# A change to a kernel

A Trainium2 kernel in raw Bass. Each change is traced through the code before it is run; then its result is given, and at the end why.

## The inputs

From the reference program:

~~~python
D_MODEL = 1024
BATCH = 1
SEQ = 512
DEPTH = 1
DEC_BATCH = 8
DEC_SEQ = 8
PAST_LEN = 1024
PAGE_SIZE = 128
HEAD_DIM = 64
N_Q_HEADS = 8
N_KV_HEADS = 2
GQA_GROUP = N_Q_HEADS // N_KV_HEADS
ATTN_WIDTH = N_Q_HEADS * HEAD_DIM
WINDOW = 128
ATTN_BLOCK = WINDOW
ROPE_THETA = 10000.0
N_GMLP_HEADS = 8
GMLP_HEAD_DIM = 64
GMLP_WIDTH = N_GMLP_HEADS * GMLP_HEAD_DIM
CHUNK = 128
MIX_WIDTH = ATTN_WIDTH + GMLP_WIDTH
Q_END = ATTN_WIDTH
K_END = Q_END + N_KV_HEADS * HEAD_DIM
V_END = K_END + N_KV_HEADS * HEAD_DIM
GU_END = V_END + GMLP_WIDTH
IN_WIDTH = GU_END + GMLP_WIDTH
N_MEM = 256
MEM_HEADS = 4
MEM_HEAD_DIM = 64
MEM_WIDTH = MEM_HEADS * MEM_HEAD_DIM
PEER_HEADS = 8
N_KEYS = 128
N_EXPERTS = N_KEYS * N_KEYS
PEER_TOPK = 16
D_KEY = 256
D_HALF = D_KEY // 2
PEER_BLOCK = 128
EPS = 1e-6
NEG_INF = -1e30
kernel_name = 'hymba_swa_sgu_peer_decode_step'
~~~

The reference program's inputs, by name, type and shape:

~~~text
x_prompt: float32 [1, 512, 1024]
x_sample: float32 [8, 8, 1024]
mem_prompt: float32 [1, 256, 1024]
cache_swa_k: float32 [1, 8, 128, 2, 64]
cache_swa_v: float32 [1, 8, 128, 2, 64]
cache_mem_k: float32 [1, 8, 256, 4, 64]
cache_mem_v: float32 [1, 8, 256, 4, 64]
g_mix: float32 [1, 1024]
w_in: float32 [1, 1024, 1792]
attn_sinks: float32 [1, 8]
g_sgu: float32 [1, 8, 64]
w_spatial: float32 [1, 8, 128, 128]
b_spatial: float32 [1, 8, 128]
g_attn_out: float32 [1, 512]
g_gmlp_out: float32 [1, 512]
w_out: float32 [1, 1024, 1024]
g_cross: float32 [1, 1024]
g_mem: float32 [1, 1024]
w_cq: float32 [1, 1024, 256]
w_mk: float32 [1, 1024, 256]
w_mv: float32 [1, 1024, 256]
w_co: float32 [1, 256, 1024]
g_ffn: float32 [1, 1024]
w_peer_q: float32 [1, 1024, 2048]
peer_sub_keys: float32 [1, 8, 2, 128, 128]
peer_u: float32 [1, 16384, 1024]
peer_v: float32 [1, 16384, 1024]
g_final: float32 [1024]
~~~

## The kernel

This version passes the check below. Parts that the changes do not touch are left out, as marked.

~~~python
from contextlib import ExitStack
import numpy as np
import concourse.bass as bass
from concourse import mybir
F32 = mybir.dt.float32
BF16 = mybir.dt.bfloat16
U32 = mybir.dt.uint32
ALU = mybir.AluOpType
ACT = mybir.ActivationFunctionType
AX_X = mybir.AxisListType.X
P = 128
D = 1024
KD = D // P
TILES = 5
NTOK = TILES * P
SAMPLES, SAMPLE_LEN = 8, 8
NS = SAMPLES * SAMPLE_LEN
PAST = 1024
HD = 64
HEADS, KV, GROUP = 8, 2, 4
NMEM = 256
MHEADS = 4
PHEADS, NKEYS, TOPK = 8, 128, 16
EPS = 1e-6
NEG = -1e30
LOWEST = -3.4028235e38
BLOCKS = 4 + 4 * PHEADS
SLOT_PHASES = ((0, (0, 1, 2, 3, 4)), (10, (0, 1, 2, 3, 4, 5)), (30, (0, 1, 2, 3, 4, 5, 7)),
               (140, (0, 1, 2, 3, 4, 5)), (270, tuple(range(9))))
WCO_BACK = 200
ROW = 2 * D
DIAGS = 6
HALF = 64
INW = 1792
CHUNKS = ((0, 512), (512, 768), (768, 1280), (1280, 1792))
ORDER = (1, 0, 2, 3, 4)
W_ORDER = [0, 4, 3, 2, 6, 1, 5, 7]
NTH = [ORDER.index(t) + 1 for t in range(TILES)]
def shape_tables():
# ... lines 40 to 44 left out
    t["eps"] = np.full((P, 1), EPS)
    t["iota"] = np.broadcast_to(np.arange(TOPK), (P, TOPK))
    seq, head, tok = r // 32, (r // 8) % 4, r % 8
    t["headsel"] = (head[:, None] == np.arange(4)[None]) * 1.0
# ... lines 49 to 71 left out
def laid_out(x):
# ... lines 73 to 87 left out
    t["gains"] = np.concatenate(cols + [bias, np.tile(bias[0:8], (16, 1))], axis=1)
# ... lines 89 to 94 left out
def hybrid_step(nc, I, O):
    ctx = ExitStack()
    with ctx:
        def sb(name, n, dt=F32):
            return ctx.enter_context(nc.sbuf_tensor(name, [P, n], dt))
        def sem(name):
            return ctx.enter_context(nc.semaphore(name))
        x_res = sb("x_res", TILES * D)
        A = sb("A", 16384)
        R = sb("R", 30272)
        ident = sb("ident", P)
        band = sb("band", 2 * P)
        eps = sb("eps", 1)
        iota = sb("iota", TOPK)
        headsel = sb("headsel", 4)
        gather = sb("gather", 2 * P)
# ... lines 111 to 116 left out
        ps = ctx.enter_context(nc.psum_tensor("ps", [P, 8 * 512], F32))
        def bank(n, w=512):
            return ps[:, n * 512:n * 512 + w]
        def v3(ap, a):
            return ap.rearrange("p (a b) -> p a b", a=a)
        def xr(t):
            return x_res[:, t * D:(t + 1) * D]
        LO, HI, ALL = slice(0, HALF), slice(HALF, P), slice(0, P)
        BOTH = v3(bank(7), 2)
        NEXT = v3(bank(6), 2)
        def quarter(n):
            return bank(7 - n // 2)[:, n % 2 * 256:(n % 2 + 1) * 256]
        def attn_rows(t):
            return LO if t == 0 else ALL
        def gate_rows(t):
            return HI if t == 0 else ALL
        def width(t):
            return NS if t == 0 else P
# ... lines 135 to 142 left out
        def w_pq(h):
            n = W_ORDER.index(h)
            return v3(A[:, n * ROW:(n + 1) * ROW], KD)
# ... lines 146 to 158 left out
        PROJ = (8192, 12288, 13952, 15616, 8192)
        def q_rows(t):
            return R[:, PROJ[t]:PROJ[t] + 512]
        def k_rows(t):
            return R[:, PROJ[t] + 512:PROJ[t] + 640]
        def v_rows_of(t):
            a = 8832 if t == 0 else 27904 + (t - 1) * P
            return R[:, a:a + P]
        def gu_rows(t):
            a = PROJ[t] + (768 if t in (0, 4) else 640)
            return R[:, a:a + 512]
        def gv_rows(t):
            a = PROJ[t] + (1280 if t in (0, 4) else 1152)
            return R[:, a:a + 512]
# ... lines 173 to 186 left out
        def M(t):
            a = 19456 + (t - 2) * D
            return v3(R[:, a:a + D], KD)
        w_cq2 = v3(R[:, 20480:22528], KD)
        def xn(t):
            a = 22528 + t % 2 * D
            return R[:, a:a + D]
# ... lines 194 to 198 left out
        def tile_T(t):
            return T0 if t == 0 else T1 if t == 1 else M(t)
        def qT_of(t):
            return qT_one if t == 1 else M(t)[:, 0:4]
        def expert_T(t):
            return T0 if t == 0 else T1 if t % 2 else M(2)
        mkT = v3(R[:, 26112:26624], 2)
        OU = R[:, 26624:27136]
# ... lines 207 to 212 left out
        def kT_of(t):
            return kT0 if t == 0 else R[:, 27392 + (t - 1) * P:27392 + t * P]
        def qcT(t):
            a = 27136 if t == 1 else 27392 + (t - 2) * 256
            return v3(R[:, a:a + 256], 2)
# ... lines 218 to 279 left out
        h_std, h_rows, h_tr, h_T = (sem(n) for n in ("h_std", "h_rows", "h_tr", "h_T"))
        n_std, n_rows, n_tr, n_T = (sem(n) for n in ("n_std", "n_rows", "n_tr", "n_T"))
        p_std, p_rows, p_tr, p_T, p_q, p_qo = (sem(n) for n in ("p_std", "p_rows", "p_tr", "p_T", "p_q", "p_qo"))
        wo_done, x1_out = sem("wo_done"), sem("x1_out")
# ... lines 284 to 294 left out
        pq_q, pq_qo, pq_t, pq_to, pq_s, pq_so = (sem(n) for n in ("pq_q", "pq_qo", "pq_t", "pq_to", "pq_s", "pq_so"))
        best_ready, gexp_ready, idx_ready = sem("best_ready"), sem("gexp_ready"), sem("idx_ready")
        landed = [sem(f"landed{i}") for i in range(len(slots))]
        gate_ready = sem("gate_ready")
        u_used, v_used = sem("u_used"), sem("v_used")
        gelu_ready, coef_ready, diag_ready, acc_added = (
            sem(n) for n in ("gelu_ready", "coef_ready", "diag_ready", "acc_added"))
        fin_std, fin_y = sem("fin_std"), sem("fin_y")
        block = ctx.enter_context(nc.Block())
        G_MIX, G_MEM, G_MRG, G_CRS = range(4)
        def chain_of(eng, s):
            state = [0]
            def count(ins):
                ins.then_inc(s, 1)
                state[0] += 1
            def hold():
                eng.wait_ge(s, state[0])
            def chain(ins):
                count(ins)
                hold()
            return chain, count, hold
        def tile_of(b):
            return (b + 4) // 8
        def tile_end(t):
            return TOPK * (8 * t + 4)
        def starts_tile(b):
            return b == 0 or b % 8 == 4
        def slot_table():
            last = {}
            for g in range(BLOCKS * TOPK):
                held = max((p for p in SLOT_PHASES if p[0] <= g), key=lambda p: p[0])[1]
                n = min(held, key=lambda i: (last.get(i, -1), held.index(i)))
                last[n] = g
                yield n
        slot_of = list(slot_table())
        def arrivals(g):
            return 16 * slot_of[:g + 1].count(slot_of[g])
        def held_by(g):
            return max((e for e in range(g) if slot_of[e] == slot_of[g]), default=None)
        PREP_AT = {1: -1, 2: 122, 3: 204, 4: 236}
        QUERY_AT = {1: 5, 2: 134, 3: 212, 4: 244}
        CROSS_AT = {1: 8, 2: 138, 3: 216, 4: 248}
        FFN_AT = {1: 28, 2: 158, 3: 237, 4: 16 * 23 + 2}
        UNIT_AT = (22, 29, 36, 43, 50, 57)
        OUT_AT = (75, 79, 83, 89, 93, 97, 103, 107, 111, 117, 121, 125)
        def query_at(s):
            return (s - 2) * TOPK + (8 if s in (4, 12) else 0)
        def query_steps(g):
            return [(s, g - query_at(s)) for s in range(BLOCKS) if 0 <= g - query_at(s) < 2 * TOPK]
        def units():
            return ((2 + u // 2, u % 2, u, at) for u, at in enumerate(UNIT_AT))
        def heads_in(r):
            return (2 * r, 2 * r + 1, 4 + 2 * r, 5 + 2 * r)
        def out_tile(n):
            return 2 + n % 3 if n < 9 else (2, 3, 4)[n - 9]
        def x1_ready(t):
            return 8 + t
        PIECES = ((LO, LO, 0, 0), (HI, HI, 1, 0), (LO, HI, 0, 1), (HI, LO, 1, 1))
        FINAL_SLOT = {18: 0, 19: 1, 21: 2, 29: 3}
        @block.sync
        def _(sp):
            def load(dst, src, s):
                sp.dma_start(dst, src).then_inc(s, 16)
            load(gains[:, :], I["gains"][:, :], ld_gains)
            for i in range(2):
                k = slice(4 * i, 4 * i + 4)
                load(mem_T[:, k], v3(I["memT"][:, :], KD)[:, k], ld_memT[i])
                load(w_mkv[:, k], v3(I["w_mkv"][:, :], KD)[:, k], ld_wmkv[i])
            def load_xT(t):
                src = I["x_sampleT"] if t == 0 else I["x_promptT"][:, (t - 1) * D:t * D]
                load(tile_T(t), v3(src, KD), ld_xT[t])
            def load_win(c):
                a, b = CHUNKS[c]
                load(w_in[c], v3(I["w_in"][:, KD * a:KD * b], KD), ld_win[c])
            def load_wpq(h):
                n = W_ORDER.index(h)
                load(w_pq(h), v3(I["w_pq"][:, n * ROW:(n + 1) * ROW], KD), ld_wpq[h % 4])
            load_xT(1)
            load_win(0)
            load(eps[:, :], I["tab_eps"][:, :], ld_tab)
            load(xr(1), I["x_prompt"][0, 0:P, :], ld_x[1])
            load(rot, v3(I["tab_rot"][:, :], TILES), ld_rot)
            for c in range(1, 4):
                load_win(c)
            load_xT(0)
            flat = I["x_sample"].rearrange("a b d -> (a b) d")
            load(xr(0)[LO], flat, ld_x[0])
            load(xr(0)[HI], flat, ld_x[0])
# ... lines 383 to 475 left out
        def _(pool):
            def small(dst, src):
                pool.dma_start(dst, src).then_inc(ld_small, 16)
# ... lines 479 to 481 left out
            pool.memset(q_bd, 0.0).then_inc(qbd_zero, 1)
            for b in range(BLOCKS):
                pool.wait_ge(idx_ready, b + 1)
                for k in range(TOPK):
                    g = b * TOPK + k
                    if held_by(g) is not None:
                        pool.wait_ge(v_used, held_by(g) + 1)
# ... lines 489 to 505 left out
        def _(act):
# ... lines 507 to 509 left out
            def mem_norm():
                act.wait_ge(ld_mem, 16)
                for j in range(2):
                    count(act.activation(junk[j], mem_x[:, j, :], ACT.Square, accum_out=ss_m[:, j:j + 1]))
                hold()
                act.activation(ss_m, ss_m, ACT.Sqrt, bias=eps[:, 0:1], scale=1.0 / D).then_inc(m_std, 1)
            def mix_norm(t):
                act.wait_ge(ld_x[t], 16 if t in (1, 2) else 32)
                chain(act.activation(junk[0], xr(t), ACT.Square, accum_out=ss_x[:, t:t + 1]))
                act.activation(ss_x[:, t:t + 1], ss_x[:, t:t + 1], ACT.Sqrt, bias=eps[:, 0:1], scale=1.0 / D)\
                   .then_inc(x_std, 1)
            def mem_out(j):
                act.wait_ge(mkv_done, j + 1)
                act.wait_ge(m_rstd, 1)
                act.activation(mk[:, j, :], bank(4 + j)[:, 0:256], ACT.Copy, scale=rs_m[:, j:j + 1]).then_inc(mkv_out, 1)
                act.activation(mv[:, j, :], bank(4 + j)[:, 256:512], ACT.Copy, scale=rs_m[:, j:j + 1]).then_inc(mkv_out, 1)
            def gates_out(t):
                act.wait_ge(pgu_done, NTH[t])
                if t == ORDER[0]:
                    act.wait_ge(mkv_done, 2)
                act.wait_ge(x_rstd, NTH[t])
                r = gate_rows(t)
                act.activation(gu_rows(t)[r], bank(2)[r], ACT.Gelu, scale=rs_x[r, t:t + 1]).then_inc(gu_out, 1)
# ... lines 533 to 541 left out
            def gating_std(t):
                act.wait_ge(gv_ssq, t + 1)
                r = gate_rows(t)
                act.activation(gv_ss[r], gv_ss[r], ACT.Sqrt, bias=eps[r, 0:1], scale=1.0 / HD).then_inc(gv_std, 1)
            def qkT_evac(t):
                act.wait_ge(qkT_done, t + 1)
                if t == 0:
                    act.activation(kT0, bank(4)[:, 256:256 + NS], ACT.Copy).then_inc(qkT_out, 1)
                    act.activation(qT_s, v3(bank(4)[:, 0:256], 4), ACT.Copy).then_inc(qkT_out, 1)
                else:
                    act.activation(kT_of(t), bank(6)[:, 0:P], ACT.Copy).then_inc(qkT_out, 1)
                    act.activation(qT_of(t), v3(bank(4), 4), ACT.Copy).then_inc(qkT_out, 1)
            def half_norm(t):
                act.wait_ge(sgu_out, t + 1)
                chain(act.activation(gv_rows(t), gu_rows(t), ACT.Square, accum_out=ss_g[:, t:t + 1]))
                act.activation(ss_g[:, t:t + 1], ss_g[:, t:t + 1], ACT.Sqrt, bias=eps[:, 0:1], scale=1.0 / 512)\
                   .then_inc(h_std, 1)
            def row_norm(t, to, done, n_ss):
                r = attn_rows(t)
                chain(act.activation(to[r], xr(t)[r], ACT.Square, accum_out=n_ss[r, t:t + 1]))
                act.activation(n_ss[r, t:t + 1], n_ss[r, t:t + 1], ACT.Sqrt, bias=eps[r, 0:1], scale=1.0 / D)\
                   .then_inc(done, 1)
# ... lines 564 to 636 left out
            act.activation(T0, v3(bank(7), KD), ACT.Copy).then_inc(f_out, 1)
            half_norm(4)
            act.wait_ge(attn_out, 2)
            chain(act.activation(pT_one.rearrange("p a b -> p (a b)")[:, 0:512], o_one, ACT.Square,
                                 accum_out=ss_a[:, 1:2]))
            act.activation(ss_a[:, 1:2], ss_a[:, 1:2], ACT.Sqrt, bias=eps[:, 0:1], scale=1.0 / 512).then_inc(n_std, 1)
            def queries_out(s):
                act.wait_ge(pq_q, s + 1)
                act.activation(q_sb, bank(4)[:, 0:256], ACT.Copy).then_inc(pq_qo, 1)
            def queriesT_out(s):
                act.wait_ge(pq_t, s + 1)
                act.activation(qT_sb, v3(bank(5)[:, 0:256], 2), ACT.Copy).then_inc(pq_to, 1)
            def scores_out(s):
                act.wait_ge(pq_s, s + 1)
                if s > 0:
                    act.wait_ge(best_ready, s)
                act.activation(ss, v3(bank(5)[:, 256:512], 2), ACT.Copy).then_inc(pq_so, 1)
            def gates(s, m):
                act.wait_ge(best_ready, s + 1)
                act.activation(gate[:, m, :], bestv, ACT.Exp, bias=negtop, accum_out=esum).then_inc(gexp_ready, 1)
            queries_out(0)
            queriesT_out(0)
            scores_out(0)
            act.wait_ge(gvn_out, TILES)
            act.activation(mv_l, mv, ACT.Copy).then_inc(mv_moved, 1)
            gates(0, 0)
            def prep(t, step):
                if step == 0:
                    act.wait_ge(*((x1_out, 2) if t == 1 else (o_add, x1_ready(t))))
                    if t == 2:
                        act.wait_ge(u_used, 4 * TOPK)
                    if t > 2:
                        act.wait_ge(l_pv, t)
                    to = xn(1) if t == 1 else xn(0) if t == 2 else U_s.rearrange("p a b -> p (a b)")
                    row_norm(t, to, p_std, ss_c)
                elif step == 3:
                    act.wait_ge(p_q, t + 1)
                    act.activation(qcT(t), v3(bank(0 if t == 2 else 2)[:, 0:256], 2), ACT.Copy).then_inc(p_qo, 1)
            act.wait_ge(sgu_out, TILES)
            prep(1, 0)
            queries_out(1)
            queriesT_out(1)
            scores_out(1)
            def ffn(t, part):
                if part == 0:
                    act.wait_ge(l_add, 2 * t)
                    if t >= 2:
                        act.wait_ge(u_used, tile_end(t - 2))
                    row_norm(t, xn(t), f_std, ss_f)
                elif part in (5, 8):
                    h = (part - 5) // 3
                    act.wait_ge(f_tr, 2 * t + h)
                    act.activation(expert_T(t)[:, 4 * h:4 * h + 4, :], v3(bank(6), 4), ACT.Copy).then_inc(f_out, 1)
            def cross(t, step):
                if step == 4:
                    act.wait_ge(l_max, t + 1)
                    for i in range(MHEADS):
                        src = (BOTH if i < 2 else NEXT)[:, i % 2, :]
                        ins = act.activation(U_s[:, i, :], src, ACT.Exp, bias=nmx[:, i:i + 1], scale=0.125,
                                             accum_out=rs[:, i:i + 1])
                    ins.then_inc(l_exp, 1)
                elif step == 8:
                    act.wait_ge(l_pT, t + 1)
                    act.activation(U_p[:, 0:4, :], v3(bank(7), 4), ACT.Copy).then_inc(l_pTo, 1)
                    act.activation(U_p[:, 4:8, :], v3(bank(6), 4), ACT.Copy)\
                       .then_inc(l_pTo, 1)
                elif step == 15:
                    act.wait_ge(l_oT, t + 1)
                    act.activation(oT_l, BOTH[:, :, 0:P], ACT.Copy).then_inc(l_oTo, 1)
            def unit(t, r, u, step):
                if step == 4:
                    act.wait_ge(a_max, u + 1)
                    for i in range(4):
                        act.activation(U_s[:, i, :], U_s[:, i, :], ACT.Exp, bias=nmx[:, 4 + i:5 + i],
                                       accum_out=rs[:, 4 + i:5 + i])
                    act.activation(es[:, 4:8], es[:, 4:8], ACT.Exp).then_inc(a_exp, 1)
                elif step == 8:
                    act.wait_ge(a_pT, u + 1)
                    act.wait_ge(*((a_pv, u) if u > 0 else (l_pv, 2)))
                    act.activation(U_p[:, 0:4, :], v3(bank(7), 4), ACT.Copy).then_inc(a_pTo, 1)
                    act.activation(U_p[:, 4:8, :], v3(bank(6), 4), ACT.Copy)\
                       .then_inc(a_pTo, 1)
                elif step == 13 and r == 1:
                    act.wait_ge(a_o, 2 * (t - 1))
                    chain(act.activation(U_p[:, 0:4, :], v3(OU, 4), ACT.Square, accum_out=ss_a[:, t:t + 1]))
                    act.activation(ss_a[:, t:t + 1], ss_a[:, t:t + 1], ACT.Sqrt, bias=eps[:, 0:1], scale=1.0 / 512)\
                       .then_inc(n_std, 1)
            def diagonal(b, k):
                g = b * TOPK + k
                col = slice(k, k + 1)
                act.wait_ge(u_used, g + 1)
                act.activation(hgelu[:, b % 2, col], hdot[:, b % 2, col], ACT.Gelu).then_inc(gelu_ready, 1)
                if k == 0:
                    act.wait_ge(gate_ready, b + 1)
                act.wait_ge(gelu_ready, g + 1)
                act.activation(coef[:, b % 2, col], gate[:, b % 4, col], ACT.Copy, scale=hgelu[:, b % 2, col])\
                   .then_inc(coef_ready, 1)
                if g >= DIAGS:
                    act.wait_ge(v_used, g - DIAGS + 1)
                act.wait_ge(coef_ready, g + 1)
                act.activation(diag[:, g % DIAGS, :], fold[:, 0:HALF], ACT.Copy, scale=coef[:, b % 2, col])\
                   .then_inc(diag_ready, 1)
            def final(t):
                act.wait_ge(acc_added, t + 1)
                spare = expert_T(1 if t == 3 else 2)
                chain(act.activation(spare, v3(xr(t), KD), ACT.Square, accum_out=stat[:, 64 + t:65 + t]))
                act.activation(stat[:, 64 + t:65 + t], stat[:, 64 + t:65 + t], ACT.Sqrt, bias=eps[:, 0:1],
                               scale=1.0 / D).then_inc(fin_std, 1)
            act.wait_ge(ld_ffn, 32)
            for b in range(BLOCKS):
                for k in range(TOPK):
                    g = b * TOPK + k
                    for n, step in query_steps(g):
                        if step == 9 and n > 1:
                            queries_out(n)
                        if step == 11 and n > 1:
                            queriesT_out(n)
                        if step == 13 and n > 1:
                            scores_out(n)
                        if step == 21:
                            gates(n, n % 4)
                    if k == 9 and b in FINAL_SLOT:
                        final(FINAL_SLOT[b])
                    diagonal(b, k)
                    for t, at in CROSS_AT.items():
                        cross(t, g - at)
                    for t, r, u, at in units():
                        unit(t, r, u, g - at)
                    for t in PREP_AT:
                        if g == PREP_AT[t]:
                            prep(t, 0)
                        if g == QUERY_AT[t] + 2 + (t > 1):
                            prep(t, 3)
                    for t, at in FFN_AT.items():
                        ffn(t, g - at)
            final(TILES - 1)
        @block.vector
        def _(dve):
            chain, _, _ = chain_of(dve, chain_v)
            def gains_of(g, a, b, w):
                return gains[:, g * KD + a:g * KD + b].unsqueeze(2).broadcast_to([P, b - a, w])
            def sample_sinks():
                dve.wait_ge(ld_small, 32)
                dve.wait_ge(ld_late, 80)
                for kv in range(KV):
                    ins = dve.tensor_tensor(tmp[:, kv * 4:kv * 4 + 4], sinks[:, kv * 4:kv * 4 + 4], headsel[:, :],
                                            ALU.mult)
                chain(ins)
                chain(dve.tensor_reduce(sinks_s[:, :], v3(tmp[:, 0:8], 2), AX_X, ALU.add))
            def mask_gating():
                dve.wait_ge(ld_gating, 16 * 19)
                dve.wait_ge(x_std, 3)
                dve.tensor_tensor(wsp, wsp, triu.unsqueeze(1).broadcast_to([P, HEADS, P]), ALU.mult)
                for h in range(HEADS):
                    ins = dve.tensor_tensor(w_smp[:, h, :].rearrange("p (b r) -> p b r", b=16),
                                            blocks.rearrange("p (b r) -> p b r", b=16),
                                            w8[:, h, :].unsqueeze(1).broadcast_to([P, 16, 8]), ALU.mult)
                ins.then_inc(w_masked, 1)
            def gained(x, g, w):
                return dve.tensor_tensor(x, x, gains_of(g, 0, KD, w), ALU.mult)
# ... lines 797 to 806 left out
                def ang(a, b, heads):
                    return rot[rows, t, a:b].unsqueeze(1).broadcast_to([nr, heads, b - a])
# ... lines 809 to 822 left out
            def mix_gain(t):
                dve.wait_ge(ld_xT[t], 16 if t < 3 else 32)
                gained(tile_T(t), G_MIX, width(t)).then_inc(xg_ready, 1)
            def mix_scale(t):
                dve.wait_ge(x_std, NTH[t])
                dve.reciprocal(rs_x[:, t:t + 1], ss_x[:, t:t + 1]).then_inc(x_rstd, 1)
                dve.wait_ge(x_rstd, NTH[t])
                chain(dve.tensor_scalar(rot[:, t, :], rot[:, t, :], rs_x[:, t:t + 1], None, ALU.mult))
            def queries_out(t):
                dve.wait_ge(pq_done, NTH[t])
                if t == TILES - 1:
                    dve.wait_ge(p_rows, 1)
                rope(bank(0), q_rows(t), t, HEADS).then_inc(q_out, 1)
                dve.wait_ge(q_out, NTH[t])
# ... lines 837 to 845 left out
            def gating_squares(t):
                r = gate_rows(t)
                gv = gv_rows(t)[r].rearrange("p (h d) -> p h d", d=HD)
                dve.wait_ge(gv_out, NTH[t])
                chain(dve.tensor_tensor(t3[r], gv, gv, ALU.mult))
                dve.tensor_reduce(gv_ss[r], t3[r], AX_X, ALU.add).then_inc(gv_ssq, 1)
                dve.wait_ge(gv_ssq, t + 1)
# ... lines 853 to 870 left out
            def half_rows(t):
                dve.wait_ge(h_std, t)
                chain(dve.reciprocal(rs_g[:, t:t + 1], ss_g[:, t:t + 1]))
                dve.tensor_scalar(gu_rows(t), gu_rows(t), rs_g[:, t:t + 1], None, ALU.mult).then_inc(h_rows, 1)
            def half_take(t):
                dve.wait_ge(h_tr, t)
                q = 3 if t == TILES - 1 else 5
                dve.tensor_tensor(tile_T(t)[:, 4:8], v3(bank(q), 4), gains_of(G_MRG, 4, 8, P), ALU.mult).then_inc(h_T, 1)
            def scale_rows(dst, src, rows, n_rs, n_ss, std, n, done):
                dve.wait_ge(std, n)
                chain(dve.reciprocal(n_rs[rows], n_ss[rows]))
                return dve.tensor_scalar(dst[rows], src[rows], n_rs[rows], None, ALU.mult).then_inc(done, 1)
# ... lines 883 to 885 left out
            dve.wait_ge(mkv_done, 2)
            queries_out(1)
            mix_gain(0)
            keys_out(1)
# ... lines 890 to 893 left out
            mix_scale(2)
            queries_out(0)
            keys_out(0)
            sample_sinks()
            mask_gating()
            gating_squares(0)
            queries_out(2)
            dve.wait_ge(qkT_out, 2)
            for bg in range(2):
# ... lines 903 to 934 left out
            gating_squares(2)
            queries_out(3)
            mix_gain(4)
            dve.wait_ge(pv_done, 1)
# ... lines 939 to 956 left out
            dve.tensor_tensor(T0[:, 4:8], v3(bank(5), KD)[:, 4:8], gains_of(G_MRG, 4, 8, NS), ALU.mult).then_inc(p_T, 1)
            queries_out(4)
            gated(2)
            half_rows(2)
            def add_halves(done, out):
                dve.wait_ge(done, 1)
                for c, rows in enumerate((LO, HI)):
                    to = xr(0)[LO, c * 512:(c + 1) * 512]
                    ins = dve.tensor_tensor(to, to, bank(7)[rows], ALU.add)
                ins.then_inc(out, 1)
# ... lines 967 to 1007 left out
            def ffn(t):
                dve.wait_ge(f_std, t + 1)
                r = attn_rows(t)
                chain(dve.reciprocal(rs_f[r, t:t + 1], ss_f[r, t:t + 1]))
                for to in (LO, HI) if t == 0 else (ALL,):
                    ins = dve.scalar_tensor_tensor(xn(t)[to], xr(t)[r], rs_f[r, t:t + 1], g_ffn[r], ALU.mult, ALU.mult)
                ins.then_inc(xn_ready, 1)
# ... lines 1015 to 1024 left out
            def attn_scaled(t, rows):
                dve.wait_ge(n_std, t)
                chain(dve.reciprocal(rs_a[:, t:t + 1], ss_a[:, t:t + 1]))
                dve.tensor_scalar(rows, rows, rs_a[:, t:t + 1], None, ALU.mult).then_inc(n_rows, 1)
            def attn_take(t):
                dve.wait_ge(n_tr, t)
                dve.tensor_tensor(tile_T(t)[:, 0:4], v3(bank(1 if t == 1 else 6), 4), gains_of(G_MRG, 0, 4, P),
                                  ALU.mult).then_inc(n_T, 1)
            dve.wait_ge(attn_out, 2)
            attn_scaled(1, o_one)
            half_take(4)
            attn_take(1)
            def top16(values, vals, inds):
                chain(dve.max(vals[:, 0:8], values))
                chain(dve.max_index(inds[:, 0:8], vals[:, 0:8], values))
                chain(dve.match_replace(values, vals[:, 0:8], values, LOWEST))
                chain(dve.max(vals[:, 8:16], values))
                return dve.max_index(inds[:, 8:16], vals[:, 8:16], values)
            def top_keys(s, c):
                if c == 0:
                    dve.wait_ge(pq_so, s + 1)
                chain(top16(ss[:, c, :], topv[:, c, :], topi[:, c, :]))
            def best_pairs(s):
                if s > 0:
                    dve.wait_ge(gexp_ready, s)
                    dve.wait_ge(idx_ready, s)
                c3 = cand.rearrange("p (a b) -> p a b", a=TOPK)
                chain(dve.tensor_tensor(c3, topv[:, 0, :].unsqueeze(2).broadcast_to([P, TOPK, TOPK]),
                                        topv[:, 1, :].unsqueeze(1).broadcast_to([P, TOPK, TOPK]), ALU.add))
                chain(top16(cand, bestv, besti))
                dve.tensor_scalar(negtop, bestv[:, 0:1], -1.0, None, ALU.mult).then_inc(best_ready, 1)
            def experts_of(s, m):
                dve.tensor_scalar(parts[:, 0, :], besti, 4, None, ALU.logical_shift_right)
                chain(dve.tensor_scalar(parts[:, 1, :], besti, 15, None, ALU.bitwise_and))
                hot = onehot.rearrange("p (a b) -> p a b", b=TOPK)
                chain(dve.tensor_tensor(hot, parts.rearrange("p c k -> p (c k)").unsqueeze(2)
                                        .broadcast_to([P, 2 * TOPK, TOPK]),
                                        iota[:, :].unsqueeze(1).broadcast_to([P, 2 * TOPK, TOPK]), ALU.is_equal))
                hot4 = onehot.rearrange("p (c a b) -> p c a b", c=2, b=TOPK)
                for c in range(2):
                    ins = dve.tensor_tensor(hot4[:, c], hot4[:, c],
                                            topi[:, c, :].unsqueeze(1).broadcast_to([P, TOPK, TOPK]), ALU.mult)
                chain(ins)
                chain(dve.tensor_reduce(chosen.rearrange("p c k -> p (c k)"), hot, AX_X, ALU.add))
                if s >= 4:
                    last = (s - 4) * TOPK + TOPK - 1
                    dve.wait_ge(landed[slot_of[last]], arrivals(last))
                dve.scalar_tensor_tensor(idx[:, m, :], chosen[:, 0, :], float(NKEYS), chosen[:, 1, :],
                                         ALU.mult, ALU.add).then_inc(idx_ready, 1)
            def finish_gates(s, m):
                dve.wait_ge(gexp_ready, s + 1)
                chain(dve.reciprocal(rsum, esum))
                dve.tensor_scalar(gate[:, m, :], gate[:, m, :], rsum, None, ALU.mult).then_inc(gate_ready, 1)
            for c in range(2):
                top_keys(0, c)
            dve.wait_ge(mv_moved, 1)
            dve.wait_ge(mem_stored, 16 * 4)
            best_pairs(0)
            experts_of(0, 0)
            finish_gates(0, 0)
            dve.wait_ge(wo_done, 3)
            dve.tensor_tensor(xr(1), xr(1), ps[:, 1024:2048], ALU.add).then_inc(x1_out, 1)
            def prep_rows(t):
                if t == 1:
                    dve.wait_ge(x1_out, 2)
                xs = xn(1) if t == 1 else xn(0) if t == 2 else U_s.rearrange("p a b -> p (a b)")
                scale_rows(xs, xr(t), ALL, rs_c[:, t:t + 1], ss_c[:, t:t + 1], p_std, t + 2, p_rows)
            def prep_take(t):
                dve.wait_ge(p_tr, t + 2)
                dst = T1 if t == 1 else M(2) if t == 2 else U_p
                src = ps[:, 0:1024] if t == 2 else ps[:, 1024:2048]
                dve.tensor_tensor(dst, v3(src, KD), gains_of(G_CRS, 0, KD, P), ALU.mult).then_inc(p_T, 1)
# ... lines 1097 to 1118 left out
            def unit(t, r, u, step):
# ... lines 1120 to 1141 left out
                elif step == 12:
                    dve.wait_ge(a_pv, u + 1)
                    if t > 2 and r == 0:
                        dve.wait_ge(n_tr, t - 1)
                    if u == 0:
                        dve.wait_ge(l_wo, 2)
                    for i in range(2):
                        ins = dve.tensor_tensor(OU[:, hs[2 * i] * HD:(hs[2 * i] + 2) * HD].rearrange("p (h d) -> p h d", d=HD),
                                                v3(bank(7)[:, i * P:(i + 1) * P], 2),
                                                rden[:, 4 + 2 * i:6 + 2 * i].unsqueeze(2).broadcast_to([P, 2, HD]), ALU.mult)
                    ins.then_inc(a_o, 1)
                elif step == 15 and r == 1:
                    attn_scaled(t, OU)
                elif step == 20 and r == 1:
                    attn_take(t)
            def out_add(n):
                t, q = out_tile(n), n // 3
                dve.wait_ge(o_mm, n + 1)
                part = xr(t)[:, q * 256:(q + 1) * 256]
                dve.tensor_tensor(part, part, bank(7 - n % 2)[:, 0:256], ALU.add).then_inc(o_add, 1)
            def add_acc(t):
                dve.wait_ge(v_used, tile_end(t))
                for n, (tokens, rows, q, c) in enumerate(PIECES):
                    to = xr(t)[LO if t == 0 else tokens, c * 512:(c + 1) * 512]
                    ins = dve.tensor_tensor(to, to, bank(2 * (t % 2) + q)[rows], ALU.add)
                    if t == 0 and n in (0, 2):
                        chain(ins)
                ins.then_inc(acc_added, 1)
            def final(t):
                dve.wait_ge(ld_ffn, 48)
                dve.wait_ge(fin_std, t + 1)
                c = stat[:, 72 + t:73 + t]
                chain(dve.reciprocal(c, stat[:, 64 + t:65 + t]))
                dve.scalar_tensor_tensor(xr(t), xr(t), c, g_fin, ALU.mult, ALU.mult).then_inc(fin_y, 1)
            for b in range(BLOCKS):
                t = tile_of(b)
                if starts_tile(b):
                    dve.wait_ge(xn_ready, t + 1)
                for k in range(TOPK):
                    g = b * TOPK + k
                    dve.wait_ge(landed[slot_of[g]], arrivals(g))
                    if g >= 2 * TOPK:
                        dve.wait_ge(gelu_ready, g - 2 * TOPK + 1)
                    u = u_rows[slot_of[g]]
                    dve.tensor_tensor_reduce(u, u, xn(t), 1.0, 0.0, ALU.mult, ALU.add, hdot[:, b % 2, k:k + 1]).then_inc(u_used, 1)
                    for n, step in query_steps(g):
                        if n == 1 and step in (16, 17):
                            top_keys(1, step - 16)
                        if n > 1 and step in (14, 15):
                            top_keys(n, step - 14)
                        if step == 18:
                            best_pairs(n)
                        if step == 20:
                            experts_of(n, n % 4)
                        if step == 23:
                            finish_gates(n, n % 4)
                    if k == 3 and b > 0 and starts_tile(b):
                        add_acc(t - 1)
                    if k == 12 and b in FINAL_SLOT:
                        final(FINAL_SLOT[b])
                    for t2, at in CROSS_AT.items():
                        cross(t2, g - at)
                    for t2, r, n, at in units():
                        unit(t2, r, n, g - at)
                    for n, at in enumerate(OUT_AT):
                        if g == at + 3:
                            out_add(n)
                    for t2, at in PREP_AT.items():
                        if g == at + (2 if t2 > 1 else 1):
                            prep_rows(t2)
                        if g == at + (6 if t2 > 1 else 5):
                            prep_take(t2)
                    for t2, at in FFN_AT.items():
                        if g == at + 2:
                            ffn(t2)
            add_acc(TILES - 1)
            final(TILES - 1)
        @block.tensor
        def _(pe):
            def product(out, lhs, rhs, n=KD):
                for k in range(n):
                    ins = pe.matmul(out, lhs(k), rhs(k), start=(k == 0), stop=(k == n - 1))
                return ins
            for j in range(2):
                for k in range(KD):
                    if j == 0 and k % 4 == 0:
                        pe.wait_ge(ld_wmkv[k // 4], 16)
                        pe.wait_ge(mg_ready, k // 4 + 1)
# ... lines 1230 to 1296 left out
            def sample_probs_T():
                pe.wait_ge(sc_exp, 1)
                for j in range(4):
                    pe.transpose(bank(7)[:, j * P:(j + 1) * P], s_smp[:, j, 0:P], ident[:, :])
                    ins = pe.transpose(bank(5)[0:NS, j * P:(j + 1) * P], s_smp[:, j, P:P + NS], ident[:, :])
                ins.then_inc(pT_done, 1)
# ... lines 1303 to 1316 left out
            def sample_rows():
                pe.wait_ge(so_exp, 1)
                for kv in range(KV):
                    for bg in range(2):
                        ins = pe.matmul(bank(7)[LO, kv * 256:(kv + 1) * 256], v3(gather[:, :], 2)[:, bg, 0:NS],
                                        o_exp[:, kv * 2 + bg, :], start=(bg == 0), stop=(bg == 1))
                ins.then_inc(so_done, 1)
            def sample_T(rows, done, split):
                for k in range(KD):
                    r, q = (HI, 5) if split and k >= 4 else (LO, 7)
                    ins = pe.transpose(bank(q)[:, k * NS:(k + 1) * NS], rows[r, k * P:(k + 1) * P], ident[r, r])
                ins.then_inc(done, 1)
            def halves_beside(lhs, rhs, n):
                for k in range(n):
                    for c, rows in enumerate((LO, HI)):
                        ins = pe.matmul(bank(7)[rows], lhs(k), rhs(k, c), start=(k == 0), stop=(k == n - 1))
                return ins
# ... lines 1334 to 1464 left out
            def heads_of(s):
                return (s, s + 4) if s < 4 else ((s + 4) % 8,)
            def q_mm(s, first=0, end=None):
                t = tile_of(s)
                if first == 0:
                    pe.wait_ge(f_out, 2 * t + 1)
                    if s > 0:
                        pe.wait_ge(pq_qo, s)
                    if s < 4:
                        pe.wait_ge(ld_wpq[s], 32)
                steps = [(j, h, k) for k in range(KD) for j, h in enumerate(heads_of(s))]
                for j, h, k in steps[first:end]:
                    rows = ALL if t > 0 else (LO, HI)[j]
                    ins = pe.matmul(bank(4)[rows, 0:256], expert_T(t)[:, k, :], w_pq(h)[:, k, :],
                                    start=(k == 0), stop=(k == KD - 1))
                if end is None or end == len(steps):
                    ins.then_inc(pq_q, 1)
            def q_T(s):
                pe.wait_ge(pq_qo, s + 1)
                if s > 0:
                    pe.wait_ge(pq_so, s)
                for j in range(2):
                    ins = pe.transpose(bank(5)[:, j * P:(j + 1) * P], q_sb[:, j * P:(j + 1) * P], ident[:, :])
                ins.then_inc(pq_t, 1)
            def scores(s):
                pe.wait_ge(pq_to, s + 1)
                if s > 0:
                    pe.wait_ge(pq_so, s)
                hs = heads_of(s)
                for j, h in enumerate(hs):
                    r = slice(0, P) if len(hs) == 1 else slice(j * NS, (j + 1) * NS)
                    for c in range(2):
                        ins = pe.matmul(bank(5)[r, 256 + c * P:256 + (c + 1) * P], qT_sb[:, c, r],
                                        skT[:, (2 * h + c) * P:(2 * h + c + 1) * P], start=True, stop=True)
                ins.then_inc(pq_s, 1)
            def attn_T(t, rows, out):
                pe.wait_ge(n_rows, t)
                for k in range(4):
                    ins = pe.transpose(out[:, k * P:(k + 1) * P], rows[:, k * P:(k + 1) * P], ident[:, :])
                ins.then_inc(n_tr, 1)
            q_mm(0)
            half_T(4)
            pe.wait_ge(h_T, 3)
            q_T(0)
            attn_T(1, o_one, bank(1))
            pe.wait_ge(sgu_out, TILES)
            pe.wait_ge(ld_sk, 16)
            scores(0)
            pe.wait_ge(n_T, 1)
            pe.wait_ge(h_T, 4)
            for c in range(2):
                product(bank(2 + c), lambda k: T1[:, k, :], lambda k: w_out[:, 2 * c:2 * c + 2, k, :]).then_inc(wo_done, 1)
            q_mm(1)
            q_T(1)
            scores(1)
            def prep(t, step):
                if step == 0:
                    pe.wait_ge(p_rows, t + 2)
                    if t == 1:
                        pe.wait_ge(x1_out, 2)
                    elif t == 2:
                        pe.wait_ge(acc_added, 1)
                    else:
                        pe.wait_ge(p_qo, t - 1)
                        pe.wait_ge(acc_added, 2)
                    xs = xn(1) if t == 1 else xn(0) if t == 2 else U_s.rearrange("p a b -> p (a b)")
                    for k in range(KD):
                        a = (0 if t == 2 else 1024) + k * P
                        ins = pe.transpose(ps[:, a:a + P], xs[:, k * P:(k + 1) * P], ident[:, :])
                    ins.then_inc(p_tr, 1)
                else:
                    c = step - 1
                    if c == 0:
                        pe.wait_ge(p_T, t + 2)
                        if t == 2:
                            pe.wait_ge(ld_wcq, 32)
                    w = w_cq if t == 1 else w_cq2
                    xT = T1 if t == 1 else M(2) if t == 2 else U_p
                    out = bank(0 if t == 2 else 2)[:, c * P:(c + 1) * P]
                    ins = product(out, lambda k: w[:, k, c * P:(c + 1) * P], lambda k: xT[:, k, :])
                    if c == 1:
                        ins.then_inc(p_q, 1)
            def ffn(t, part):
                if part in (3, 6):
                    h = (part - 3) // 3
                    pe.wait_ge(xn_ready, t + 1)
                    pe.wait_ge(l_add, 2 * t)
                    if t == 1 and h == 0:
                        pe.wait_ge(a_pTo, 2)
                    if h == 1:
                        pe.wait_ge(f_out, 2 * t)
                    for k in range(4):
                        ins = pe.transpose(bank(6)[:, k * P:(k + 1) * P], xn(t)[:, (4 * h + k) * P:(4 * h + k + 1) * P],
                                           ident[:, :])
                    ins.then_inc(f_tr, 1)
# ... lines 1560 to 1598 left out
            def unit(t, r, u, step):
                keys = slice(27392 + (t - 2) * P, 27392 + t * P)
                if step == 0:
                    if u == 0:
                        pe.wait_ge(p_qo, 1)
                        pe.wait_ge(qkT_out, 2 * TILES)
                    else:
                        pe.wait_ge(a_sc, u)
                    for j in range(2):
                        for rows, q in ((LO, 2), (HI, 3)):
                            ins = pe.matmul(bank(q)[:, j * 256:(j + 1) * 256], qT_of(t)[rows, 2 * r + j, :], R[rows, keys], start=True, stop=True)
                    ins.then_inc(a_qk, 1)
                elif step == 6:
                    pe.wait_ge(a_exp, u + 1)
                    if u == 0:
                        pe.wait_ge(l_add, 2)
                    else:
                        pe.wait_ge(a_o, u)
                    if u == 1:
                        pe.wait_ge(f_out, 3)
                    if r == 1:
                        pe.wait_ge(n_T, t - 1)
                    for i in range(8):
                        ins = pe.transpose(quarter(i // 2)[:, i % 2 * P:(i % 2 + 1) * P],
                                           U_s[:, i // 2, (i % 2) * P:(i % 2 + 1) * P], ident[:, :])
                    ins.then_inc(a_pT, 1)
                elif step == 9:
                    pe.wait_ge(a_pTo, 2 * u + 2)
                    for i in range(4):
                        for c in range(2):
                            ins = pe.matmul(bank(7)[:, i * HD:(i + 1) * HD], U_p[:, 2 * i + c, :],
                                            v_rows_of(t - 1 + c)[:, (i // 2) * HD:(i // 2 + 1) * HD], start=(c == 0),
                                            stop=(c == 1))
                    ins.then_inc(a_pv, 1)
                elif step == 17 and r == 1:
                    pe.wait_ge(a_pTo, 2 * min(u + 2, 6))
                    attn_T(t, OU, bank(6))
            def out_piece(n):
                t, q = out_tile(n), n // 3
                pe.wait_ge(ld_wout, 32 + 16 * (q + 1))
                pe.wait_ge(n_T, t)
                if n >= 2:
                    pe.wait_ge(o_add, n - 1)
                product(bank(7 - n % 2)[:, 0:256], lambda k: M(t)[:, k, :], lambda k: w_piece[:, k, :]).then_inc(o_mm, 1)
            def expert(b, k):
                g, t = b * TOPK + k, tile_of(b)
                first, last = starts_tile(b) and k == 0, g + 1 == tile_end(t)
                if first and t >= 2:
                    pe.wait_ge(acc_added, t - 1)
                if first and t == 1:
                    pe.wait_ge(a_sc, 6)
                if first and t == 2:
                    pe.wait_ge(p_qo, 2)
                if first and t == 3:
                    pe.wait_ge(p_qo, 4)
                pe.wait_ge(diag_ready, g + 1)
                for tokens, rows, q, c in PIECES:
                    ins = pe.matmul(bank(2 * (t % 2) + q)[rows], diag[tokens, g % DIAGS, :],
                                    v_rows[slot_of[g]][tokens, c * 512:(c + 1) * 512], start=first, stop=last)
                ins.then_inc(v_used, 1)
            pe.wait_ge(attn_out, 2)
            for b in range(BLOCKS):
                for k in range(TOPK):
                    g = b * TOPK + k
                    for t, r, u, at in units():
                        if g > at:
                            unit(t, r, u, g - at)
                    for t, r, u, at in units():
                        if g == at:
                            unit(t, r, u, 0)
                    for n, at in enumerate(OUT_AT):
                        if g == at:
                            out_piece(n)
                    for t in PREP_AT:
                        if g == PREP_AT[t] + (3 if t > 1 else 2):
                            prep(t, 0)
                        for c in range(2):
                            if g == QUERY_AT[t] + c:
                                prep(t, 1 + c)
                    for t, at in CROSS_AT.items():
                        cross(t, g - at)
                    for t, at in FFN_AT.items():
                        ffn(t, g - at)
                    expert(b, k)
                    for n, step in query_steps(g):
                        if n > 1 and step < KD:
                            w = len(heads_of(n))
                            q_mm(n, w * step, w * step + w)
                        if n > 1 and step == 9:
                            q_T(n)
                        if n > 1 and step == 11:
                            scores(n)
_INS = ['x_prompt', 'x_sample', 'mem_prompt', 'cache_swa_k', 'cache_swa_v', 'cache_mem_v', 'attn_sinks', 'g_sgu',
        'w_co', 'g_ffn', 'g_final']
_OUTS = {"y_p": (1, 512, D), "y_s": (8, 8, D), "swa_k_p": (1, 1, P, KV, HD), "swa_v_p": (1, 1, P, KV, HD),
         "mem_k": (1, 1, NMEM, MHEADS, HD), "mem_v": (1, 1, NMEM, MHEADS, HD),
         "swa_k_s": (1, 8, P, KV, HD), "swa_v_s": (1, 8, P, KV, HD), "sgu_v": (1, 8, 8, HEADS, HD)}
def kernel(**inputs):
    import concourse.bacc as _bacc
    from concourse.bass_utils import run_bass_kernel_spmd as _run
    nc = _bacc.Bacc("TRN2", target_bir_lowering=False, num_devices=1)
    arrays, I, O = {}, {}, {}
    for name in _INS:
        a = np.ascontiguousarray(inputs[name])
        arrays[f"in_{name}"] = a
        I[name] = nc.dram_tensor(f"in_{name}", a.shape, F32, kind="ExternalInput").ap()
    for name, a in laid_out({k: np.asarray(v) for k, v in inputs.items()}).items():
        arrays[f"in_{name}"] = a
        I[name] = nc.dram_tensor(f"in_{name}", a.shape, F32, kind="ExternalInput").ap()
    for name, a in shape_tables().items():
        arrays[f"tab_{name}"] = a
        I["tab_" + name] = nc.dram_tensor(f"tab_{name}", a.shape, F32, kind="ExternalInput").ap()
    for name, shape in _OUTS.items():
        O[name] = nc.dram_tensor(f"out_{name}", shape, F32, kind="ExternalOutput").ap()
    hybrid_step(nc, I, O)
    r = _run(nc, [arrays], core_ids=[0])
    return tuple(r.results[0][f"out_{name}"] for name in _OUTS)
~~~

## The check

Each version is built for the chip and then run in the instruction-level simulator with its race detector on. The run must end, and the outputs must be finite and agree with the reference within bounds. A version can fail by a data race, a semaphore race, a deadlock, NaN or inf, wrong values, a read of memory that it has not written, or a refusal by the build. The simulator fills memory that was never written with NaN and refuses most reads of bytes that still belong to an earlier tile.

## Change 1, to the kernel above

~~~diff
--- before.py
+++ after.py
@@ -331,16 +331,16 @@
             return 16 * slot_of[:g + 1].count(slot_of[g])
         def held_by(g):
             return max((e for e in range(g) if slot_of[e] == slot_of[g]), default=None)
-        PREP_AT = {1: -1, 2: 122, 3: 204, 4: 236}
-        QUERY_AT = {1: 5, 2: 134, 3: 212, 4: 244}
-        CROSS_AT = {1: 8, 2: 138, 3: 216, 4: 248}
-        FFN_AT = {1: 28, 2: 158, 3: 237, 4: 16 * 23 + 2}
-        UNIT_AT = (22, 29, 36, 43, 50, 57)
+        PREP_AT = {1: 0, 2: 122, 3: 204, 4: 236}
+        QUERY_AT = {1: 6, 2: 134, 3: 212, 4: 244}
+        CROSS_AT = {1: 9, 2: 138, 3: 216, 4: 248}
+        FFN_AT = {1: 29, 2: 158, 3: 237, 4: 16 * 23 + 2}
+        UNIT_AT = (21, 30, 37, 44, 51, 58)
         OUT_AT = (75, 79, 83, 89, 93, 97, 103, 107, 111, 117, 121, 125)
         def query_at(s):
-            return (s - 2) * TOPK + (8 if s in (4, 12) else 0)
+            return (s - 2) * TOPK + (8 if s in (2, 3, 4, 12) else 0)
         def query_steps(g):
-            return [(s, g - query_at(s)) for s in range(BLOCKS) if 0 <= g - query_at(s) < 2 * TOPK]
+            return [(s, g - query_at(s)) for s in range(2, BLOCKS) if 0 <= g - query_at(s) < 2 * TOPK]
         def units():
             return ((2 + u // 2, u % 2, u, at) for u, at in enumerate(UNIT_AT))
         def heads_in(r):
@@ -673,10 +673,6 @@
                     act.wait_ge(p_q, t + 1)
                     act.activation(qcT(t), v3(bank(0 if t == 2 else 2)[:, 0:256], 2), ACT.Copy).then_inc(p_qo, 1)
             act.wait_ge(sgu_out, TILES)
-            prep(1, 0)
-            queries_out(1)
-            queriesT_out(1)
-            scores_out(1)
             def ffn(t, part):
                 if part == 0:
                     act.wait_ge(l_add, 2 * t)
@@ -746,12 +742,20 @@
             for b in range(BLOCKS):
                 for k in range(TOPK):
                     g = b * TOPK + k
+                    if g == 3:
+                        queries_out(1)
+                    if g == 5:
+                        queriesT_out(1)
+                    if g == 7:
+                        scores_out(1)
+                    if g == 13:
+                        gates(1, 1)
                     for n, step in query_steps(g):
-                        if step == 9 and n > 1:
+                        if step == 9:
                             queries_out(n)
-                        if step == 11 and n > 1:
+                        if step == 11:
                             queriesT_out(n)
-                        if step == 13 and n > 1:
+                        if step == 13:
                             scores_out(n)
                         if step == 21:
                             gates(n, n % 4)
@@ -1184,10 +1188,16 @@
                         dve.wait_ge(gelu_ready, g - 2 * TOPK + 1)
                     u = u_rows[slot_of[g]]
                     dve.tensor_tensor_reduce(u, u, xn(t), 1.0, 0.0, ALU.mult, ALU.add, hdot[:, b % 2, k:k + 1]).then_inc(u_used, 1)
+                    if g in (8, 9):
+                        top_keys(1, g - 8)
+                    if g == 10:
+                        best_pairs(1)
+                    if g == 11:
+                        experts_of(1, 1)
+                    if g == 14:
+                        finish_gates(1, 1)
                     for n, step in query_steps(g):
-                        if n == 1 and step in (16, 17):
-                            top_keys(1, step - 16)
-                        if n > 1 and step in (14, 15):
+                        if step in (14, 15):
                             top_keys(n, step - 14)
                         if step == 18:
                             best_pairs(n)
@@ -1514,9 +1524,6 @@
             pe.wait_ge(h_T, 4)
             for c in range(2):
                 product(bank(2 + c), lambda k: T1[:, k, :], lambda k: w_out[:, 2 * c:2 * c + 2, k, :]).then_inc(wo_done, 1)
-            q_mm(1)
-            q_T(1)
-            scores(1)
             def prep(t, step):
                 if step == 0:
                     pe.wait_ge(p_rows, t + 2)
@@ -1680,13 +1687,19 @@
                     for t, at in FFN_AT.items():
                         ffn(t, g - at)
                     expert(b, k)
+                    if g in (0, 1):
+                        q_mm(1, 8 * g, 8 * g + 8)
+                    if g == 3:
+                        q_T(1)
+                    if g == 5:
+                        scores(1)
                     for n, step in query_steps(g):
-                        if n > 1 and step < KD:
+                        if step < KD:
                             w = len(heads_of(n))
                             q_mm(n, w * step, w * step + w)
-                        if n > 1 and step == 9:
+                        if step == 9:
                             q_T(n)
-                        if n > 1 and step == 11:
+                        if step == 11:
                             scores(n)
 _INS = ['x_prompt', 'x_sample', 'mem_prompt', 'cache_swa_k', 'cache_swa_v', 'cache_mem_v', 'attn_sinks', 'g_sgu',
         'w_co', 'g_ffn', 'g_final']
~~~

### Trace

1. The diff, in order.
 - Schedule constants: `PREP_AT[1]` -1 to 0, `QUERY_AT[1]` 5 to 6, `CROSS_AT[1]` 8 to 9, `FFN_AT[1]` 28 to 29. `UNIT_AT` becomes (21, 30, 37, 44, 51, 58). `OUT_AT` stays.
 - `query_at`: s = 2 and 3 start 8 later (8 and 24). `query_steps` starts from s = 2.
 - ScalarE: `prep(1, 0)` and stage 1's three evacuations leave the prologue. They appear in the loop at g = 0 (through `PREP_AT`), 3, 5 and 7, and `gates(1, 1)` at 13.
 - VectorE: `top_keys(1, ...)` at g = 8 and 9, `best_pairs(1)` at 10, `experts_of(1, 1)` at 11, `finish_gates(1, 1)` at 14.
 - TensorE: `q_mm(1)` split over g = 0 and 1, `q_T(1)` at 3, `scores(1)` at 5; banks 4 and 5.

2. The split of `q_mm(1)`. `heads_of(1)` is (1, 5), so `steps` has 16 entries. The calls cover 0..8 and 8..16. The first waits `f_out` 1, `pq_qo` 1 and `ld_wpq[1]` 32; the second has end == 16 and increments `pq_q` to 2. Rows LO and HI of bank 4 hold one open group each, in different quadrants. The matmuls between the halves are `expert(0, 1)`, into banks 0 and 1. This place is closed.

3. Does stage 1 deadlock? ScalarE at g = 3 waits `pq_q` 2, issued by TensorE after `expert(0, 1)`, which needs `diag_ready` 2 from `diagonal(0, 1)`: earlier. `q_T(1)` needs `pq_qo` 2, given before `diagonal(0, 3)`. ScalarE at 5 needs `pq_t` 2 from TensorE at 3, and at 7 needs `pq_s` 2 from TensorE at 5. VectorE at 8 needs `pq_so` 2. `gates(1, 1)` at 13 needs `best_ready` 2 from VectorE at 10, and `finish_gates` at 14 needs `gexp_ready` 2. `idx_ready` 2 comes at g = 11, ahead of g = 16. Every wait points backwards.

4. Stages 2 and 3. For s = 2: matmuls g = 8..15, transposes 17, scores 19, top keys 22 and 23, pairs 26, experts 28, gates 29, finish 31; block 2 starts at 32. For s = 3: matmuls 24..31, experts 44, finish 47; block 3 starts at 48. s = 4 begins at 40, as before; its top keys at 54 follow `experts_of(3)` at 44. `esum`, `negtop` and `besti` keep their `best_ready`, `gexp_ready` and `idx_ready` waits. TensorE reads T0 until g = 31 instead of 23. The map of T0 and any slot over it, and the pool waits at first slot use, are left out.

5. `prep(1)`. ScalarE g = 0, VectorE rows g = 1, TensorE transposes g = 2 after `p_rows` 3 and `x1_out` 2, VectorE take g = 5 after `p_tr` 3, products g = 6 and 7, evacuation g = 8. Writing T1 at g = 5 is safe: `p_tr` 3 follows the `wo_done` products that read T1, and matmuls complete in program order.

6. Unit 0 moved two trips nearer `cross(1)`. TensorE `unit` step 6 is now at g = 27, waiting `l_add` 2, and is called before `cross(1, 18)` in the same trip. Formerly the trip was 28, with cross step 20. Does TensorE issue the second `l_wo` by step 17? The lines of `cross` that decide are left out, so a deadlock here is possible but not shown.

7. Unit 1 and `ffn(1)`. Unit 1 step 6 is at g = 36 and waits `f_out` 3. TensorE `ffn(1, 6)` is at 35, ScalarE `ffn(1, 8)` at 37. ScalarE's `diagonal` at 37 needs only `v_used` 32, already given by experts 0..35. Bank 6 is covered by `a_pTo` 2 before `ffn` and `f_out` 3 after it. It closes.

8. Middle units. Unit 1 step 17 at g = 47 needs `a_pTo` 6 (unit 2 step 8, g = 45) and `n_rows` 2 (g = 45). Unit 3 step 6 at g = 50 needs `n_T` 2, from unit 1 step 20 at g = 50 on VectorE. VectorE does not need `expert` 50 to get there, since slots are reused about seven trips apart. Closed.

9. The last unit against `OUT_AT`, which did not move. Unit 5 (t = 4, r = 1) starts at 58. TensorE step 17 is g = 75: `attn_T(t, OU, bank(6))`. VectorE step 20 is g = 78: `attn_take(4)` reads `v3(bank(1 if t == 1 else 6), 4)`, bank 6. Formerly these were 74 and 77.

10. Bank 7 first. `out_piece(0)` at g = 75 writes bank 7 and comes after the step 17 call in the same trip. That call waits `n_rows` 4, which follows VectorE's step 12 read of bank 7. Closed.

11. Bank 6. `out_piece(1)` at g = 79 writes `bank(7 - n % 2)[:, 0:256]`, bank 6. Its waits are `ld_wout` 48 and `pe.wait_ge(n_T, t)` with `out_tile(1)` = 3, so `n_T` 3. That is `attn_take(3)`, not 4. The `o_add` wait needs n >= 2. Does anything else order it after `attn_take(4)`, whose increment is `n_T` 4?

12. The indirect path: before trip 79 TensorE ran `expert` for g = 78, which waited `diag_ready` 79. ScalarE's `diagonal` for 78 waited `u_used` 79, carried by VectorE's `tensor_tensor_reduce` of g = 78. Formerly `attn_take(4)` was issued in trip 77, ahead of that reduce in VectorE's queue, so this chain covered it. Now `attn_take(4)` is issued in trip 78, after the reduce, since the unit calls follow it in the loop body. The newest VectorE increment known to TensorE precedes the read.

13. Other waits on TensorE between g = 75 and 79: query stage 6 starts at 64, with its step 11 at 75; stage 5 is at step 30 and stage 7 starts at 80. `prep(2)` starts at 125 on TensorE, and `ffn(2)` at 161. `expert(4, 14)` waits only `diag_ready`. None names `n_T` 4 or `o_add`. `out_piece(2)` at 83 would wait `n_T` 4, one piece too late.

14. So TensorE's write to bank 6, all partitions, columns 0:256, has no order against VectorE's read of bank 6, columns 0:512. The Trainium skill's PSUM page says that two engines on one bank and quadrant at once collide, and that access must be guarded by a semaphore. VectorE might finish first in practice, but only by timing.

15. Weighing: the missing order at g = 78/79 follows from printed lines and holds on every schedule, so the race detector should meet it. The unseen `cross` step at g = 27 could stop the run earlier, but that is unproven. Wrong values from an overwritten `attn_take(4)` would be a consequence of the race. The forecast is a PSUM data race on bank 6 between `attn_take(4)` and `out_piece(1)`.

Verdict before the run: it fails with a data race (chance of passing: 7 in 100).

### Result

The version failed with a data race.

~~~text
PsumBankConflict: PSUM bank conflict (core 0): DVE READ(ps) and the earlier PE WRITE(ps) both use PSUM bank 6, partitions 0-31, and nothing orders them: the earlier instruction is PE instruction #1102 and engine DVE is only synchronized with PE instructions through #1085.
Prior Instruction I-12959 :  PE Matmult out=[dt.float32@ps_set+3072:[[4096, 128], [1, 256]]] in=[dt.float32@R_set+18432:[[30272, 128], [1, 256]], dt.float32@R_set+20992:[[30272, 128], [1, 128]]] start_tensor_calc=False stop_tensor_calc=False tile_size=(128, 128) tile_position=(0, 0) 
Current Instruction I-8364 : DVE TensorTensor wait:S[n_tr]>=4 out=[dt.float32@R_set+21504:[[30272, 128], [1, 512]]] in=[dt.float32@ps_set+3072:[[4096, 128], [1, 512]], dt.float32@gains_set+16:[[48, 128], [1, 4], [0, 128]]] op=AluOpType.mult  update:S[n_T]++1
~~~

## Trying a fix

Steps 11 to 14 found this: PE #1102 is a matmul of `out_piece(1)` into bank 6, and the DVE read waiting `n_tr` 4 is `attn_take(4)`. The piece must wait for that read's own increment, `n_T` 4; other pieces are ordered already.

~~~diff
--- before.py
+++ after.py
@@ -1644,5 +1644,5 @@
                 t, q = out_tile(n), n // 3
                 pe.wait_ge(ld_wout, 32 + 16 * (q + 1))
-                pe.wait_ge(n_T, t)
+                pe.wait_ge(n_T, 4 if n == 1 else t)
                 if n >= 2:
                     pe.wait_ge(o_add, n - 1)
~~~

`n_T` 4 is raised by the bank 6 read itself, so `out_piece(1)` cannot start before it. The new risk is a deadlock: VectorE reaches that read in trip 78, needing `n_tr` 4 from TensorE trip 75 and `pq_so` 7, which rests on `scores(6)` in trip 75. Both lie before the new wait. Pieces 0 and 2 onward keep their order. A later fault in left-out lines is possible, but the schedule after trip 79 is nearly unchanged. Chance of passing: 86 in 100.

The patched version passed the check.

The run confirms that one changed wait in `out_piece` closes the race and that the new wait does not deadlock; the patched version was not run on a chip. The patch cures the fault and gives up only the unsafe overlap of piece 1 with `attn_take(4)`. Starting piece 1 at 80 in `OUT_AT` would likely restore the indirect order, since `expert` 79 then precedes it. That place was not run.

## Why change 1 failed

The deciding rule, that unordered access by two engines to one bank and quadrant is a conflict, is in the message and the Trainium skill's PSUM page. Before the change the cover was indirect: `attn_take(4)` stood in trip 77, ahead of the reduce of trip 78 whose increment reached TensorE before the piece.

A chip can be harmed (not run): by that page an overlap raises `PSUM_COLLISION` and corrupts reads. By the code, an early write replaces two of the four transposed blocks even without overlap.

The trace in hindsight. The forecast of the trace was right. Steps 11 and 12 decided it, and both hold.

Step 7 is false where it says "needs only `v_used` 32". `diagonal` at g = 37 also runs `act.wait_ge(u_used, g + 1)`, here 38, and waits on its own `gelu_ready` and `coef_ready`. The closure stands: the slot of 37 was last held by 30, so it needs `v_used` 31, and experts 0..35 give 36.

Step 6 rested on left-out lines of `cross`. Its possible deadlock is settled, since the failing run got past that trip and the patched version, with the same trips, passed. Step 4's slot map for T0 also lay in left-out lines; that pass reports no fault there.

To carry over. When a hand-placed schedule moves a PSUM reader by a trip and leaves the next writer of that bank in place, check that the writer still waits for something that covers that reader: its own increment, or that of a later compute instruction of the same engine, directly or through a chain. If the order came through another chain, check on which side of that chain's increment the reader is now issued.
